# A change to a kernel

A Trainium2 kernel in Tile. Each change is traced through the code before it is run; then its result is given, and at the end why.

## The inputs

From the reference program:

~~~python
D_MODEL = 1024
BATCH = 1
SEQ = 1024
DEPTH = 2
N_A = DEPTH // 2
N_B = DEPTH - N_A
EXPAND = 2
A_WIDTH = EXPAND * D_MODEL
POOL_WINDOWS = (2, 4, 8, 16)
N_POOL_GROUPS = len(POOL_WINDOWS)
GROUP_WIDTH = A_WIDTH // N_POOL_GROUPS
HEAD_DIM = 64
N_HEADS = D_MODEL // HEAD_DIM
N_KV_HEADS = max(1, N_HEADS // 8)
GQA_GROUPS = N_HEADS // N_KV_HEADS
B_WIDTH = N_HEADS * HEAD_DIM
WINDOW = 128
BLOCK = 128
N_BUCKETS = 32
MAX_DISTANCE = 128
EPS = 1e-6
NEG_INF = -1e30
kernel_name = "yoco_pool_swa_sink_hybrid"
_drawn_inputs = setup_inputs
def setup_inputs(seed: int = 0) -> dict:
    key = jax.random.key(seed)
    ks = jax.random.split(key, 18)
    D, E, GW = D_MODEL, A_WIDTH, GROUP_WIDTH
    nrm = jax.random.normal
    f32 = jnp.float32
    return {
        "x": nrm(ks[0], (BATCH, SEQ, D), f32),
        "c": nrm(ks[1], (BATCH, D), f32),
        "norm_g": 1.0 + 0.05 * nrm(ks[2], (DEPTH, D), f32),
        "ada_w": 0.5 * D ** -0.5 * nrm(ks[3], (DEPTH, D, 3 * D), f32),
        "ada_b": 0.02 * nrm(ks[4], (DEPTH, 3 * D), f32),
        "a_w_in": D ** -0.5 * nrm(ks[5], (N_A, D, 2 * E), f32),
        "a_w_group": GW ** -0.5 * nrm(ks[6], (N_A, N_POOL_GROUPS, GW, GW), f32),
        "a_scale": 1.0 + 0.1 * nrm(ks[7], (N_A, E), f32),
        "a_w_out": E ** -0.5 * nrm(ks[8], (N_A, E, D), f32),
        "kv_norm_g": 1.0 + 0.05 * nrm(ks[9], (D,), f32),
        "kv_ada_w": 0.5 * D ** -0.5 * nrm(ks[10], (D, 2 * D), f32),
        "kv_ada_b": 0.02 * nrm(ks[11], (2 * D,), f32),
        "w_kv": D ** -0.5 * nrm(ks[12], (D, 2 * N_KV_HEADS * HEAD_DIM), f32),
        "b_w_in": D ** -0.5 * nrm(ks[13], (N_B, D, 2 * B_WIDTH), f32),
        "b_sinks": 0.5 * nrm(ks[14], (N_B, N_HEADS), f32),
        "b_w_out": B_WIDTH ** -0.5 * nrm(ks[15], (N_B, B_WIDTH, D), f32),
        "rel_bias": 0.5 * nrm(ks[16], (N_BUCKETS, N_HEADS), f32),
        "final_g": 1.0 + 0.05 * nrm(ks[17], (D,), f32),
    }
def setup_inputs(seed=0):
    import zlib
    import numpy as np
    out = dict(_drawn_inputs(seed))
    spreads = {}
    factors = {'norm_g': 3.9,
     'ada_b': 3.756,
     'a_scale': 2.896,
     'kv_norm_g': 8.0,
     'kv_ada_b': 8.0,
     'b_sinks': 64.0,
     'rel_bias': 3.267}
    for name, (base, spread) in spreads.items():
        noise = np.random.default_rng([zlib.crc32(name.encode()), seed]).standard_normal(out[name].shape)
        drawn = base * np.exp(spread * noise) if base else spread * noise
        out[name] = __import__('jax').numpy.asarray(drawn.astype(out[name].dtype))
    for name, factor in factors.items():
        out[name] = (out[name] * factor).astype(out[name].dtype)
    return out
~~~

## The kernel

This version passes the check below. Parts that the changes do not touch are left out, as marked.

~~~python
from contextlib import ExitStack
import numpy as np
import concourse.bacc as _bacc
import concourse.bass as bass
import concourse.tile as _tile
from concourse import mybir
from concourse.bass_utils import run_bass_kernel_spmd as _run
from concourse.masks import make_identity
from concourse._compat import with_exitstack
F32 = mybir.dt.float32
F32R = mybir.dt.float32r
AF = mybir.ActivationFunctionType
ALU = mybir.AluOpType
PSUM = bass.MemoryType.PSUM
P = 128
D = 1024
T = 1024
H = 512
KT = D // P
WINDOWS = (2, 4, 8, 16)
EPS = 1e-6
NEG = -1e30
PAD = 16
C_ADAB, C_NG, C_KVB, C_KVG, C_ASC, C_FG, C_SINK = 0, 48, 64, 80, 88, 104, 112
NPACK = 128
LAGS = (6.0, 6.0)
GAPS = (6.9, 6.9, 6.6, 6.6, 6.6, 6.6, 6.6, 6.6)
FIRST = 3.2
PREP = (2.6, 4.0, 2.5)
FINISH = (1.0, 0.5)
AFTER = (0.1, 0.8, 1.4)
STEP = (1.0, 1.75, 2.1)
LATE = 5
ADA = (0, 0, 0, 2, 4, 4, 4, 4, 4, 4, 1, 1, 1, 1, 0, 0)
STAGED = (0, 0, 0, 0, 0, 0, 1, 1, 2, 2, 1, 1, 1, 1, 1, 0)
ENDS = (0, 1, 3, 5, 7)
CONST_FILL = 44
SLOT_FILL = 32
@with_exitstack
def trunk(ctx, tc, xT, c, pack, ada_first, ada_rest, wu0_in, wg0_in, wa, wg, wao, wkv,
          wb, wbo, bias_in, outT):
    nc = tc.nc
    mm = nc.tensor.matmul
    cp = ctx.enter_context(tc.tile_pool(name="const", bufs=1))
    xp = ctx.enter_context(tc.tile_pool(name="xres", bufs=1))
    wp = ctx.enter_context(tc.tile_pool(name="wts", bufs=2))
    hp = ctx.enter_context(tc.tile_pool(name="hpool", bufs=8))
    sp = ctx.enter_context(tc.tile_pool(name="small", bufs=2))
    pp = ctx.enter_context(tc.tile_pool(name="psum", bufs=1, space=PSUM))
    kp = ctx.enter_context(tc.tile_pool(name="kept", bufs=1, space=bass.MemoryType.DRAM))
    BANKS = {"d": 4, "S": 2, "tp": 1, "o": 1}
    def bank(tag):
        return pp.tile([P, H], F32, tag=tag, name="ps_" + tag, bufs=BANKS[tag])
    pair_at = [1]
    def bank_pair():
        i = pair_at[0]
        pair_at[0] += 1
        return bank("d"), bank(("S", "tp", "S", "o")[i % 4])
    def half(q):
        return slice(q * H, (q + 1) * H)
    pk = cp.tile([P, NPACK], F32, name="pk")
    xt, xk = [], []
    def new_x():
        xt[:] = [xp.tile([P, 2, T], F32, tag="x", name="x", bufs=4) for _ in range(KT // 2)]
        xk[:] = [xt[k // 2][:, k % 2, :] for k in range(KT)]
    new_x()
    ident = cp.tile([P, P], F32, name="ident")
    make_identity(nc, ident)
    ones = cp.tile([P, 1], F32, name="ones")
    nc.vector.memset(ones, 1.0)
    invd = cp.tile([P, 1], F32, name="invd")
    nc.vector.memset(invd, 1.0 / D)
    mhalf = cp.tile([P, 8], F32, name="mhalf")
    nc.vector.memset(mhalf, -0.5)
    rcnt = cp.tile([P, 16], F32, name="rcnt")
    for i in range(16):
        nc.gpsimd.memset(rcnt[:, i:i + 1], float(np.float32(1.0) / np.float32(i + 1)))
    asch = cp.tile([P, 16], F32, name="asch")
    nsink = cp.tile([P, 16], F32, name="nsink")
    early = cp.tile([P, 1], F32, name="early")
    nc.scalar.activation(early, ones, AF.Exp)
    adac = cp.tile([P, 64], F32, name="adac")
    acol = cp.tile([P, 28], F32, name="acol")
    cp.tile([P, CONST_FILL], F32, name="fill")
    def split_w(raw):
        wh = wp.tile([P, 1024], F32R, tag="wh", name="wh")
        nc.scalar.copy(out=wh, in_=raw)
        wl = wp.tile([P, 1024], F32R, tag="wl", name="wl")
        nc.vector.tensor_sub(out=wl, in0=raw, in1=wh.bitcast(F32))
        return wh, wl
    def fetch(*srcs):
        r = []
        for src in srcs:
            r.append(wp.tile([P, 1024], F32, tag="raw", name="raw"))
            nc.sync.dma_start(r[-1], src)
        return r
    def load_w(src):
        return split_w(*fetch(src))
    kept_w, turns = {}, [0]
    def keep(key, hi, lo, queue=nc.sync):
        kept_w[key] = [kp.tile([P, 1024], F32, name="kw") for _ in range(2)]
        for dst, src in zip(kept_w[key], (hi, lo)):
            queue.dma_start(dst, src.bitcast(F32))
    def pair_tiles():
        tags = (("raw", "raw"), ("wh", "wl"), ("wh", "wl"))[turns[0] % 3]
        turns[0] += 1
        return [wp.tile([P, 1024], F32R, tag=t, name="w2") for t in tags]
    def rstd_stats(sq, n, more=None):
        st = bank("o")
        for i, t in enumerate((sq,) if more is None else (sq, more)):
            for j in range(n):
                mm(st[:, j:j + 1], t[:, j * P:(j + 1) * P], invd, start=i == 0 and j == 0,
                   stop=j == n - 1 and (i == 1 or more is None))
        v = sp.tile([P, 8], F32, tag="v", name="v")
        nc.vector.tensor_scalar_add(out=v[:, :n], in0=st[:, :n], scalar1=EPS)
        rs = sp.tile([P, 8], F32, tag="rs", name="rs")
        nc.gpsimd.tensor_tensor(out=rs[:, :n], in0=v[:, :n], in1=mhalf[:, :n], op=ALU.pow)
        return rs
    def rstd_spread(rs, n):
        bc = bank("tp")
        for j in range(n):
            mm(bc[:, j * P:(j + 1) * P], rs[:, j:j + 1].broadcast_to([P, P]), ident,
               start=True, stop=True)
        return bc
    def mod_h(xn, a, b, h):
        nc.scalar.activation(h, xn, AF.Identity, bias=b, scale=a)
    def mod_l(xn, a, b, h, l, f_eng=None, l_eng=None):
        if f_eng is nc.scalar:
            nc.scalar.activation(xn, xn, AF.Identity, bias=b, scale=a)
        else:
            nc.vector.tensor_scalar(out=xn, in0=xn, scalar1=a, scalar2=b,
                                    op0=ALU.mult, op1=ALU.add)
        (l_eng or nc.gpsimd).tensor_sub(out=l, in0=xn, in1=h.bitcast(F32))
    def split_mod(xn, a, b, h, l, f_eng=None):
        mod_h(xn, a, b, h)
        mod_l(xn, a, b, h, l, f_eng)
    def xn_tile(k, q, rb, xn=None):
        if xn is None:
            xn = sp.tile([P, H], F32, tag="xn", name="xn", bufs=5)
        nc.vector.tensor_mul(out=xn, in0=xk[k][:, half(q)], in1=rb)
        return xn
    sqh = [None, None]
    sq_t = {}
    def square_s(n, q):
        xs = xk[n][:, half(q)]
        if n == 0:
            sqh[q] = sp.tile([P, H], F32, tag="xn", name="sqh", bufs=5)
            nc.scalar.activation(sqh[q], xs, AF.Square)
        else:
            sq_t[n, q] = sp.tile([P, H], F32, tag="xn", name="sq", bufs=5)
            nc.scalar.activation(sq_t[n, q], xs, AF.Square)
    def square_a(n, q, add=None):
        if n:
            (add or nc.vector).tensor_add(out=sqh[q], in0=sqh[q], in1=sq_t.pop((n, q)))
    def square_add(n, q, add=None):
        square_s(n, q)
        square_a(n, q, add)
    def dense_mm(ps, w, off, acts, k, n):
        lh, ll = w[0][:, off + k * P:off + (k + 1) * P], w[1][:, off + k * P:off + (k + 1) * P]
        mm(ps, lh, acts(k, 0), start=k == 0, stop=False)
        mm(ps, lh, acts(k, 1), start=False, stop=False)
        mm(ps, ll, acts(k, 0), start=False, stop=k == n - 1)
    def passes(ps, w, off, acts, n, start=True, stop=True):
        for k in range(n):
            lh = w[0][:, off + k * P:off + (k + 1) * P]
            ll = w[1][:, off + k * P:off + (k + 1) * P]
            for s, (lhs, hl) in enumerate(((lh, 0), (lh, 1), (ll, 0))):
                for q, p in ps:
                    mm(p, lhs, acts(k, hl, q), start=start and k == 0 and s == 0,
                       stop=stop and k == n - 1 and s == 2)
    with ExitStack() as sa:
        ap = sa.enter_context(tc.tile_pool(name="apool", bufs=1))
        def tmp():
            return ap.tile([P, 2 * PAD + T], F32, tag="tmp", name="tmp", bufs=3)[:, :PAD + T]
        def unit(name, dtype=F32R, shape=(P, 2, 2, H)):
            return ap.tile(list(shape), dtype, tag="h", name=name, bufs=6)
        slots_at = []
        def slot(name):
            if not slots_at:
                slots_at.append(ap.tile([P, SLOT_FILL], F32, name="fill2"))
            return ap.tile([P, 2, H], F32R, tag="wo", name=name, bufs=4)
        dp = sa.enter_context(tc.tile_pool(name="dram", bufs=1, space=bass.MemoryType.DRAM))
        first_t = unit("first", F32, (P, 2, T))
        cact = ap.tile([P, T], F32, name="cact")
        nc.scalar.dma_start(cact[0:1, :], c)
        def ada_dot(raw, ca, col, bcol):
            nc.vector.tensor_tensor_reduce(
                out=raw, in0=raw, in1=ca, scale=0.5, scalar=pk[:, bcol:bcol + 1],
                op0=ALU.mult, op1=ALU.add, accum_out=adac[:, col:col + 1])
        rest_cols = ([(16 + i, C_ADAB + 16 + i) for i in range(8)]
                     + [(48 + i, C_KVB + i) for i in range(16)]
                     + [(24 + i, C_ADAB + 24 + i) for i in range(24)])
        rest_at = [0]
        def ada_step():
            if rest_at[0] < len(rest_cols):
                i = rest_at[0]
                raw = tmp()[:, :T]
                nc.sync.dma_start(raw, ada_rest[i])
                ada_dot(raw, cact, *rest_cols[i])
                rest_at[0] += 1
        def mod_scale(dst, sc, g, n=8):
            nc.vector.scalar_tensor_tensor(
                out=acol[:, dst:dst + n], in0=adac[:, sc:sc + n], scalar=1.0,
                in1=pk[:, g:g + n], op0=ALU.add, op1=ALU.mult)
        wgr = unit("wgr", F32, (P, 4, H))
        wgs = [hp.tile([P, 4, H], F32R, tag="h", name="wgs") for _ in range(2)]
        wus, w0 = [], [unit("w0") for _ in range(4)]
        second_t = ap.tile([P, 2, T], F32, tag="szu", name="second", bufs=1)
# ... lines 209 to 213 left out
        def fetch_c(ci, parts=(slice(0, T),)):
            nc.sync.dma_start(wgr[:, ci, :], wg0_in[ci])
            raws[ci] = wp.tile([P, 1024], F32, tag="raw", name="raw")
            for cols in parts:
                nc.sync.dma_start(raws[ci][:, cols], wu0_in[ci, :, cols])
        def fetch_x(q, ks):
            for k in ks:
                nc.sync.dma_start(xk[k][:, half(q)], xT[k * P:(k + 1) * P, half(q)])
        def fetch_ada(k):
            ads[k] = [wp.tile([P, T], F32, tag=t, name="ad") for t in ("wh", "wl")]
            for i in range(2):
                last = nc.sync.dma_start(ads[k][i], ada_first[k, :, i, :]).ins
            return last
        def split_wg(ci):
            nc.scalar.copy(out=wgs[0][:, ci, :], in_=wgr[:, ci, :])
            nc.gpsimd.tensor_sub(out=wgs[1][:, ci, :], in0=wgr[:, ci, :],
                                 in1=wgs[0][:, ci, :].bitcast(F32))
        def split_wu(ci, cols=slice(0, T)):
            if len(wus) <= ci:
                wus.append(hp.tile([P, 2, T], F32R, tag="h", name="wu"))
            w = wus[ci]
            nc.scalar.copy(out=w[:, 0, cols], in_=raws[ci][:, cols])
            nc.vector.tensor_sub(out=w[:, 1, cols], in0=raws[ci][:, cols],
                                 in1=w[:, 0, cols].bitcast(F32))
        def join_mm(m, ps, ci, passes=(0, 1, 2)):
            for s in passes:
                a, b = ((0, 0), (0, 1), (1, 0))[s]
                mm(ps, wus[ci][:, a, m * P:(m + 1) * P], wgs[b][:, ci, :],
                   start=ci == 0 and s == 0, stop=ci == 3 and s == 2)
        def joined_h(*ms):
            for m in ms:
                nc.scalar.copy(out=w0[m // 2][:, m % 2, 0, :], in_=jb[m])
        def joined_l(*ms):
            for m in ms:
                w = w0[m // 2][:, m % 2]
                nc.vector.tensor_sub(out=w[:, 1, :], in0=jb[m], in1=w[:, 0, :].bitcast(F32))
        def dots(k, i, gain=True):
            ada_dot(ads[k][i], cact, 8 * i + k, C_ADAB + 8 * i + k)
            if i and gain:
                gain_col(k)
        def gain_col(k):
            g = pk[:, C_NG + k:C_NG + k + 1]
            nc.scalar.activation(acol[:, k:k + 1], adac[:, 8 + k:9 + k], AF.Identity,
                                 bias=g, scale=g)
        blk, blk_k = {}, {}
        def block(k, q):
            c, i = k // 4, k % 4
            if (q, c) == (1, 0):
                if (k, q) not in blk_k:
                    t = slot("a21")
                    blk_k[k, q] = t[:, 0, :], t[:, 1, :]
            elif (k, q) not in blk_k:
                if (q, c, i // 2) not in blk:
                    blk[q, c, i // 2] = hp.tile([P, 2, 2, H], F32R, tag="h", name="ha")
                t = blk[q, c, i // 2]
                blk_k[k, q] = t[:, i % 2, 0, :], t[:, i % 2, 1, :]
            return blk_k[k, q]
        def first_parts(k, q):
            return (acol[:, k:k + 1], adac[:, k:k + 1], *block(k, q))
        def first_f(k, q):
            return xk[k][:, half(q)]
        def first_h(k, q):
            a, b, h, _ = first_parts(k, q)
            nc.vector.scalar_tensor_tensor(out=first_f(k, q), in0=first_f(k, q), scalar=a,
                                           in1=rbs[q], op0=ALU.mult, op1=ALU.mult)
            nc.scalar.activation(h, first_f(k, q), AF.Identity, bias=b, scale=1.0)
        def first_l(k, q):
            _, b, h, l = first_parts(k, q)
            nc.vector.scalar_tensor_tensor(out=l, in0=first_f(k, q), scalar=b,
                                           in1=h.bitcast(F32), op0=ALU.add, op1=ALU.subtract)
        psu = {}
        def first_mm(k, q, passes=(0, 1, 2)):
            if k == 0 and 0 in passes:
                for i in range(4):
                    psu[i, q] = bank(("d", ("tp", "o", "S", "S")[i])[q])
            order = [(s, i) for s in passes for i in range(4)]
            if (k, q) == (KT - 1, 1):
                order.sort(key=lambda e: e[1])
            for s, i in order:
                w, hl = ((0, 0), (1, 0), (0, 1))[s]
                mm(psu[i, q], w0[k // 2][:, k % 2, w, i * P:(i + 1) * P], block(k, q)[hl],
                   start=k == 0 and s == 0, stop=k == KT - 1 and s == 2)
        sq2 = [[t[:, 1, half(i)] for i in range(2)] for t in (first_t, second_t)]
        sqs = {}
        def squares(q, *ks):
            for n in ks:
                if n < 2:
                    sqs[n, q] = sq2[q][n]
                elif n % 2 == 0:
                    t = tmp()
                    sqs[n, q], sqs[n + 1, q] = t[:, half(0)], t[:, half(1)]
                nc.scalar.activation(sqs[n, q], xk[n][:, half(q)], AF.Square)
        def adds(q, *ks):
            for n in ks:
                s = sq2[q][n % 2]
                nc.vector.tensor_add(out=s, in0=s, in1=sqs[n, q])
        def fold(q):
            nc.vector.tensor_add(out=sq2[q][0], in0=sq2[q][0], in1=sq2[q][1])
            return sq2[q][0]
        ET = mybir.EngineType
        with tc.manual_schedule(engines={ET.PE, ET.Activation, ET.DVE, ET.Pool, ET.SP}):
            fetch_c(0, (half(0), half(1)))
            nc.sync.dma_start(pk, pack)
# ... lines 317 to 325 left out
            def warm(n):
                for _ in range(n):
                    mm(warm_bank[:, :P], ident, ident, start=True, stop=True)
            def join_all(ci, ms=range(6), s=(0, 1, 2)):
                for m in ms:
                    join_mm(m, jb[m], ci, s)
# ... lines 332 to 408 left out
            for k in (4, 1, 5, 2, 6, 3, 7):
                if k == 3:
                    first_raw = fetch(wa[16])
                if k != 4:
                    last_load = fetch_ada(k)
# ... lines 414 to 425 left out
        last = [next(i for i in reversed(traced) if i.engine == e)
                for e in (ET.Activation, ET.DVE, ET.Pool)] + [last_load]
        ring = [0]
        def next_bank():
            i = ring[0]
            ring[0] += 1
            return bank(("d", "tp", "d", "o", "d", "S", "d", "S")[i % 8])
        def gemm_full(w, off, acts, n):
            ps = next_bank(), next_bank()
            passes(list(enumerate(ps)), w, off, acts, n)
            return ps
        def shifted(name="u"):
            u = tmp()
            nc.gpsimd.memset(u[:, 0:PAD], 0.0)
            return u
        def pooled(g, u):
# ... lines 442 to 448 left out
            fix = ap.tile([P, 16], F32, tag="fix", name="fix", bufs=2)
# ... lines 450 to 459 left out
        def pool_split(g, ct, u):
            cur = pooled(g, u)
            p = pts[ct] = xp.tile([P, 2, T], F32R, tag="x", name="p", bufs=4)
            nc.scalar.copy(out=p[:, 0, :], in_=cur)
            nc.vector.tensor_sub(out=p[:, 1, :], in0=cur, in1=p[:, 0, :].bitcast(F32))
        sums_t = [[], [], [], []]
        def sum_part(i, j, hl):
            return sums_t[i][j // 2][:, j % 2, hl, :]
        def block_sums(j):
            if j % 2 == 0:
                for i in range(4):
                    sums_t[i].append(hp.tile([P, 2, 2, H], F32R, tag="h", name="hs") if i == 0
# ... lines 472 to 489 left out
        def weight_blocks(raws):
            ws = [None] * 7
            def new(i):
                t = (wp.tile([P, 2, H], F32R, tag=("wh", "wl")[i in (1, 5)], name="ws")
                     if i in (0, 1, 4, 5) else slot("ws"))
                ws[i] = t
            for i in (0, 1, 2, 6, 3, 4, 5):
                new(i)
            full = lambda: sp.tile([P, H], F32, tag="xn", name="tw", bufs=5)
            b11, b21 = raws[0][:, half(0)], raws[0][:, half(1)]
            b12, b22 = raws[1][:, half(0)], raws[1][:, half(1)]
            def split(i, src):
                nc.scalar.copy(out=ws[i][:, 0, :], in_=src)
                nc.vector.tensor_sub(out=ws[i][:, 1, :], in0=src, in1=ws[i][:, 0, :].bitcast(F32))
            def diff(a, b):
                t = full()
                nc.vector.tensor_sub(out=t, in0=a, in1=b)
                return t
# ... lines 508 to 516 left out
            split(6, t4)
            return ws
        def product(ps, w, acts, start):
            for k in range(4):
                lh, ll = w[:, 0, k * P:(k + 1) * P], w[:, 1, k * P:(k + 1) * P]
                for s, (lhs, hl) in enumerate(((lh, 0), (lh, 1), (ll, 0))):
                    mm(ps, lhs, acts(k, hl), start=start and k == 0 and s == 0,
                       stop=k == 3 and s == 2, skip_group_check=True)
        def pair_products(ws, evac):
            b_acts = lambda q, c: lambda k, hl: block(4 * c + k, q)[hl]
            s_acts = lambda i: lambda k, hl: sum_part(i, k, hl)
            def seed(src):
                ps = next_bank()
                with tc.high_priority():
                    nc.scalar.copy(out=ps, in_=src)
                return ps
            a, e = next_bank(), next_bank()
            product(a, ws[0], b_acts(0, 0), True)
            b = seed(a)
            product(e, ws[1], s_acts(0), True)
            p5 = sp.tile([P, H], F32, tag="xn", name="p5", bufs=5)
            with tc.high_priority():
                nc.scalar.copy(out=p5, in_=e)
            product(a, ws[2], s_acts(1), False)
            c = seed(a)
            product(b, ws[3], b_acts(0, 1), False)
            evac(0, 0, b, None)
            product(a, ws[4], s_acts(2), False)
            d = seed(a)
            evac(1, 1, a, p5)
            product(c, ws[5], s_acts(3), False)
            evac(1, 0, c, p5)
            product(d, ws[6], b_acts(1, 1), False)
            evac(0, 1, d, None)
        def take_u(u, q, ps, more):
            dst = u[:, PAD + q * H:PAD + (q + 1) * H]
            if more is None:
                nc.scalar.copy(out=dst, in_=ps)
            else:
                nc.vector.tensor_add(out=dst, in0=ps, in1=more)
        def take_z(sz, q, ps, more):
            if more is not None:
                nc.vector.tensor_add(out=ps, in0=ps, in1=more)
            nc.scalar.activation(sz[:, half(q)], ps, AF.Tanh, scale=0.5)
            nc.vector.scalar_tensor_tensor(
                out=sz[:, half(q)], in0=sz[:, half(q)], scalar=1.0, in1=ps,
                op0=ALU.add, op1=ALU.mult)
        def residual(n, q, ps, col):
            xs = xk[n][:, half(q)]
            nc.vector.scalar_tensor_tensor(out=xs, in0=ps, scalar=adac[:, col + n:col + n + 1],
                                           in1=xs, op0=ALU.mult, op1=ALU.add)
        kept_g = [dp.tile([P, T], F32, name=f"kept_g{i}") for i in range(14)]
        kept_y = [dp.tile([P, T], F32, name=f"kept_y{i}") for i in range(4)]
        z_acts = lambda k, hl, q: block(k, q)[hl]
        def gated(i, ys, sz):
            gf = tmp()[:, :T] if ys[1] is None else ys[1]
            for q in range(2):
                nc.vector.scalar_tensor_tensor(
                    out=gf[:, half(q)], in0=ys[0][q], scalar=asch[:, i:i + 1],
                    in1=sz[:, half(q)], op0=ALU.mult, op1=ALU.mult)
            if i < 14:
                nc.sync.dma_start(kept_g[i], gf)
            return gf
        def sz_tile():
            return ap.tile([P, 2, T], F32, tag="szu", name="sz", bufs=1)
        def pool_first(i):
            u = shifted()
            for q in range(2):
                take_u(u, q, psu[i, q], None)
            nc.sync.dma_start(kept_y[i], pooled(0, u))
        gate_tiles = [None]
        def first_gate(d, w):
            ps = gemm_full(w, 0, z_acts, KT)
            if d % 2 == 0:
                gate_tiles[0] = sz_tile()
            sz = gate_tiles[0][:, d % 2, :]
            for q in range(2):
                take_z(sz, q, ps[q], None)
            y = tmp()[:, :T]
            nc.sync.dma_start(y, kept_y[d])
            gated(d, ([y[:, half(q)] for q in range(2)], y), sz)
        def plain_u(g, ct, w):
            ps = gemm_full(w, 0, z_acts, KT)
            u = shifted()
            for q in range(2):
                take_u(u, q, ps[q], None)
            pool_split(g, ct, u)
        def pair_w(kind, g, j):
            if kind == "Y":
                return load_w(wg[g, j])
            t = (16 if kind == "Z" else 0) + 4 * g + 2 * j
            return weight_blocks(fetch(wa[t], wa[t + 1]))
        steps = [("U", 1, 1)]
        for g in range(1, 4):
            if g > 1:
                steps += [("U", g, 0), ("U", g, 1)]
            steps += [("Z", g, 0), ("Y", g, 0), ("Z", g, 1), ("Y", g, 1)]
        with ExitStack() as after:
            for ins in last:
                after.enter_context(tc.issue_after(ins))
            with tc.manual_schedule(engines={ET.PE, ET.Activation, ET.DVE, ET.Pool}):
                w = split_w(*first_raw)
                pool_first(0)
                pool_first(1)
                for d in range(4):
                    nxt = load_w(wa[16 + d + 1] if d < 3 else wa[4])
                    if d in (1, 2):
                        pool_first(d + 1)
                    block_sums(d)
                    first_gate(d, w)
                    w = nxt
                nxt = load_w(wa[5])
                plain_u(1, 0, w)
                plain_u(1, 1, nxt)
        g_parts, g_units = {}, {}
        def split_g(k, raws):
            if k % 2 == 0:
                g_units[0] = hp.tile([P, 2, 2, H], F32R, tag="h", name="gh")
                if k < 12:
                    g_units[1] = unit("gh")
                elif k == 12:
                    g_units[1] = ap.tile([P, 2, 2, H], F32R, tag="szu", name="gh", bufs=1)
            for q in range(2):
                t = slot("gh") if q == 1 and k >= 14 else g_units[q][:, k % 2]
                g_parts[k, q] = t[:, 0, :], t[:, 1, :]
                nc.scalar.copy(out=t[:, 0, :], in_=raws[q])
                nc.vector.tensor_sub(out=t[:, 1, :], in0=raws[q], in1=t[:, 0, :].bitcast(F32))
        def gather(*ks):
            for k in ks:
                if k % 2 or k in (4, 6):
                    raws = [sp.tile([P, H], F32, tag="xn", name="gr", bufs=5) for _ in range(2)]
                    for q in range(2):
                        nc.sync.dma_start(raws[q], kept_g[k][:, half(q)])
                else:
                    raw = tmp()[:, :T]
                    nc.sync.dma_start(raw, kept_g[k])
                    raws = [raw[:, half(q)] for q in range(2)]
                split_g(k, raws)
        def again_x(*ks):
            for k in ks:
                for q in range(2):
                    nc.sync.dma_start(xk[k][:, half(q)], xT[k * P:(k + 1) * P, half(q)])
        with tc.manual_schedule(engines={ET.PE}):
            nxt = pair_w(*steps[0])
            for i, (kind, g, j) in enumerate(steps):
                w, nxt = nxt, pair_w(*steps[i + 1]) if i + 1 < len(steps) else None
                if kind == "U":
                    parts = []
                    pair_products(w, lambda *args: parts.append(args))
                    for t in (1, 0):
                        u = shifted()
                        for tt, q, ps, more in parts:
                            if tt == t:
                                take_u(u, q, ps, more)
                        pool_split(g, 2 * j + t, u)
                elif kind == "Z":
                    gate_tiles[0] = sz = sz_tile()
                    pair_products(w, lambda t, q, ps, more: take_z(sz[:, t, :], q, ps, more))
                    for _ in range(5 * j if g < 3 else 0):
                        ada_step()
                    if (g, j) == (3, 1):
                        gather(0, 1, 2, 3)
                else:
                    for t in range(2):
                        ps = gemm_full(w, t * 512, lambda k, hl, q: pts[k][:, hl, half(q)], 4)
                        gf = gated(4 * g + 2 * j + t, (ps, None), gate_tiles[0][:, t, :])
                        if (g, j) == (3, 1):
                            split_g(14 + t, [gf[:, half(q)] for q in range(2)])
                    for _ in range(2 if g < 3 else 0):
                        ada_step()
            def half_w(n, hf):
                return load_w(wao[n, hf])
            def g_acts(hf):
                return lambda k, hl, q: g_parts[8 * hf + k, q][hl]
            order = ([(0, 0), (1, 0), (0, 1), (1, 1)]
                     + [(n, hf) for n in range(2, KT) for hf in range(2)])
            ws, outs = {}, {}
            staged = [1, 8, 9, 2, 3, 10, 11, 4, 5, 12, 13]
            stage_hi = []
            def stage():
                i = staged.pop(0)
                raw = tmp()[:, :1024]
                nc.gpsimd.dma_start(raw, wb[i])
                hi = stage_hi[len(staged) % 2].rearrange("p a c -> p (a c)")
                nc.scalar.copy(out=hi, in_=raw)
                lo = raw.bitcast(F32R)
                nc.vector.tensor_sub(out=lo, in0=raw, in1=hi.bitcast(F32))
                keep(("b", i), hi, lo, nc.gpsimd)
            ws[0, 0] = half_w(0, 0)
            gather(4, 5, 6, 7)
            for i, (n, hf) in enumerate(order):
                if i + 1 < len(order):
                    ws[order[i + 1]] = half_w(*order[i + 1])
                if i == 0:
                    gather(8, 9)
                    new_x()
                    again_x(0)
                    gather(10, 11, 12, 13)
                elif i < 8:
                    again_x(i)
                qs = (0, 1) if n < LATE else (0,)
                if hf == 0:
                    outs[n] = [next_bank() for _ in qs]
                passes([(q, outs[n][q]) for q in qs], ws[n, hf], 0, g_acts(hf), KT,
                       hf == 0, hf == 1)
                for _ in range(ADA[i]):
                    ada_step()
                if STAGED[i] and not stage_hi:
                    stage_hi += [slot("stage") for _ in range(2)]
                for _ in range(STAGED[i]):
                    stage()
                if hf == 1:
                    for q in qs:
                        residual(n, q, outs[n][q], 16)
                    for q in qs:
                        square_add(n, q)
            assert rest_at[0] == len(rest_cols) and not staged
            mod_scale(8, 56, C_KVG)
            mod_scale(16, 32, C_NG + 8)
        late = list(range(LATE, KT))[::-1]
        def last_chunk(i):
            n, c = late[i // 4], i % 4
            if c == 0:
                got[n] = bank(("S", "d")[i // 4 % 2])
            passes([(1, got[n])], ws[n, c // 2], (c % 2) * 512,
                   lambda k, hl, q: g_parts[4 * c + k, q][hl], 4, c == 0, c == 3)
        class Modulated:
            act = False
            def __init__(self, q, rb, a0, shift):
                self.q, self.rb, self.a0, self.shift, self.tiles = q, rb, a0, shift, []
                self.xn = {}
            def fold_h(self, k, f):
                if k % 2 == 0:
                    self.tiles.append(hp.tile([P, 2, 2, H], F32R, tag="h", name="hm"))
                a, b, h = self.args(k)
                self.xn[k] = f
                nc.vector.scalar_tensor_tensor(out=f, in0=xk[k][:, half(self.q)], scalar=a,
                                               in1=self.rb, op0=ALU.mult, op1=ALU.mult)
                nc.scalar.activation(h, f, AF.Identity, bias=b, scale=1.0)
            def fold_l(self, k):
                _, b, h = self.args(k)
                nc.vector.scalar_tensor_tensor(
                    out=self.tiles[k // 2][:, k % 2, 1, :], in0=self.xn.pop(k), scalar=b,
                    in1=h.bitcast(F32), op0=ALU.add, op1=ALU.subtract)
            def step(self, k):
                self.step_h(k)
                self.step_l(k)
            def args(self, k):
                a, b = self.a0 + k, self.shift + k
                return acol[:, a:a + 1], adac[:, b:b + 1], self.tiles[k // 2][:, k % 2, 0, :]
            def step_h(self, k, xn=None):
                if k % 2 == 0:
                    self.tiles.append(hp.tile([P, 2, 2, H], F32R, tag="h", name="hm"))
                self.xn[k] = xn_tile(k, self.q, self.rb, xn)
                mod_h(self.xn[k], *self.args(k))
            def step_l(self, k, l_eng=None):
                mod_l(self.xn.pop(k), *self.args(k), self.tiles[k // 2][:, k % 2, 1, :],
                      nc.scalar if self.act else None,
                      l_eng)
            def __call__(self, k, i, q=0):
                return self.tiles[k // 2][:, k % 2, i, :]
        rb = slot("rb")[:, 0, :].bitcast(F32)
        hk0 = Modulated(0, rb, 8, 48)
        h10 = Modulated(0, rb, 16, 24)
        got = {}
        plan = []
        def at(t, f, *args):
            plan.append((t, len(plan), f, args))
        def put(k, f, *args):
            got[k] = f(*args)
        def step_h(m, k):
            if k % 2 == 0:
                got["xn"] = tmp()
            m.fold_h(k, got["xn"][:, half(k % 2)])
        def get_raw(key, src):
            lraw[key] = fetch(src)[0]
        def take_h(key):
            w = (ws if isinstance(key, tuple) else got)[key] = [
                wp.tile([P, 1024], F32R, tag=t, name=t) for t in ("wh", "wl")]
            nc.scalar.copy(out=w[0], in_=lraw[key])
        def take_l(key):
            w = (ws if isinstance(key, tuple) else got)[key]
            nc.vector.tensor_sub(out=w[1], in0=lraw.pop(key), in1=w[0].bitcast(F32))
            if key in again:
                keep(again[key], *w)
        lraw = {}
        again = {"wk": ("kv", 0), "wv": ("kv", 1), "wq": ("b", 0)}
        NT = 12 * 0.2157
        nl = 4 * len(late)
        weights = ([((n, hf), wao[n, hf]) for n in late[1:] for hf in range(2)]
                   + [("wk", wkv[0]), ("wv", wkv[1]), ("wq", wb[0])])
        for i, (key, src) in enumerate(weights):
            t = NT * 2 * (i + 1)
            at(t - 4 * NT + 1.31 if i > 1 else -1.0, get_raw, key, src)
            at(t + 0.05, take_h, key)
            at(t + 1.3, take_l, key)
        for i in range(nl):
            at(NT * i, last_chunk, i)
            if i % 4 == 3:
                t, n = NT * (i + 1), late[i // 4]
                at(t + AFTER[0], lambda n: residual(n, 1, got[n], 16), n)
                at(t + AFTER[1], square_s, n, 1)
                at(t + AFTER[2], square_a, n, 1)
        at(NT - 0.01, lambda: put("st", rstd_stats, sqh[0], 4))
        at(2 * NT - 0.01, lambda: nc.scalar.copy(out=rb, in_=rstd_spread(got["st"], 4)))
        for i in range(16):
            m = (hk0, h10)[i // 8]
            t = 2 * NT + STEP[0] + STEP[1] * i
            at(t, step_h, m, i % 8)
            at(t + STEP[2], m.fold_l, i % 8)
        for j, w in enumerate(("wk", "wv")):
            for k in range(KT):
                def kv_mm(j, k, w):
                    if k == 0:
                        got["ps" + w] = bank("d")
                    dense_mm(got["ps" + w], got[w], 0, hk0, k, KT)
                at(NT * nl + NT * 2 * j + NT / 4 * k, kv_mm, j, k, w)
        with tc.manual_schedule(engines={ET.PE, ET.Activation, ET.DVE, ET.Pool}):
            for _, _, f, args in sorted(plan, key=lambda e: e[:2]):
                f(*args)
    bp = ctx.enter_context(tc.tile_pool(name="bpool", bufs=1))
    bias = bp.tile([P, 16, P], F32, name="bias")
    nc.scalar.dma_start(bias, bias_in)
    tri = bp.tile([P, 2, P], mybir.dt.int8, name="tri")
# ... lines 841 to 843 left out
    KH = [bp.tile([P, T], F32R, name=f"KH{i}") for i in range(2)]
    KL = [bp.tile([P, T], F32R, name=f"KL{i}") for i in range(2)]
    VS = bp.tile([P, 16, 2, 64], F32R, name="VS")
    KSTEP = 3 * 0.2133
    def gemm_steps(w, off, acts, n, done, cols=H):
        ps = bank("d")[:, :cols]
        for k in range(n):
            dense_mm(ps, w, off, acts, k, n)
            yield KSTEP * cols / H
        done(ps)
    def keys(q, hk, ps=None):
        def done(ps):
            cols = half(q)
            for kv in range(2):
                a, b = slice(kv * 64, kv * 64 + 64), slice((1 - kv) * 64, (1 - kv) * 64 + 64)
                nc.scalar.copy(out=KH[kv][a, cols], in_=ps[a, :])
                nc.scalar.copy(out=KH[kv][b, cols], in_=ps[a, :])
                hs = KH[kv][a, cols].bitcast(F32)
                nc.vector.tensor_sub(out=KL[kv][a, cols], in0=ps[a, :], in1=hs)
                nc.vector.tensor_sub(out=KL[kv][b, cols], in0=ps[a, :], in1=hs)
        if ps is not None:
            return done(ps)
        return ("kv", 0), lambda w: gemm_steps(w, 0, hk, KT, done)
    vts = {}
    def values(q, hk, ps=None):
        def done(ps):
            vts[q] = bp.tile([P, H], F32, tag="ol", name="vt", bufs=1)
            nc.scalar.copy(out=vts[q], in_=ps)
        if ps is not None:
            return done(ps)
        return ("kv", 1), lambda w: gemm_steps(w, 0, hk, KT, done)
    def values_split(q):
        def run(w):
            ps = bank("d")
            for j in range(4):
                nc.tensor.transpose(ps[:, j * P:(j + 1) * P], vts[q][:, j * P:(j + 1) * P], ident)
            pv = ps.rearrange("p (s c) -> p s c", c=64)
            vh, vl = VS[:, q * 8:q * 8 + 8, 0, :], VS[:, q * 8:q * 8 + 8, 1, :]
            nc.scalar.copy(out=vh, in_=pv)
            nc.vector.tensor_sub(out=vl, in0=pv, in1=vh.bitcast(F32))
            yield 0.43
        return None, run
    qts, szs = {}, {}
    def queries(q, r, j, h1):
        def run(w):
            if j == 0:
                pool, tag, bufs = (bp, "q2", 2) if r < 2 else (hp, "h", 8)
                qts[q, r] = pool.tile([P, 2, 2, H], F32R, tag=tag, name="qt", bufs=bufs)
            qt = qts[q, r]
            def done(ps):
                for e in range(2):
                    a, b = slice(e * 64, e * 64 + 64), slice((1 - e) * 64, (1 - e) * 64 + 64)
                    nc.scalar.activation(qt[a, j, e, :], ps[a, :], AF.Copy, scale=0.125)
                    nc.vector.scalar_tensor_tensor(
                        out=qt[b, j, e, :], in0=ps[a, :], scalar=0.125,
                        in1=qt[a, j, e, :].bitcast(F32), op0=ALU.mult, op1=ALU.subtract)
            yield from gemm_steps(w, 0, h1, KT, done)
        return ("b", 2 * r + j), run
    def gates(q, r, j, h1):
        def run(w):
            if j == 0:
                szs[q, r, "tile"] = bp.tile([P, 2, H], F32, tag="szb", name="szb", bufs=2)
            sz = szs[q, r, "tile"]
            def done(ps):
                nc.scalar.activation(sz[:, j, :], ps, AF.Tanh, scale=0.5)
                nc.vector.scalar_tensor_tensor(out=sz[:, j, :], in0=sz[:, j, :], scalar=1.0,
                                               in1=ps, op0=ALU.add, op1=ALU.mult)
                if j == 1:
                    szs[q, r] = sz
            yield from gemm_steps(w, 0, h1, KT, done)
        return ("b", 8 + 2 * r + j), run
    done_blocks = set()
    def attend(q, r, b):
# ... lines 917 to 919 left out
        pt = bp.tile([P, 4, P + 8], F32, tag="P", name="pt", bufs=2)
        nc.gpsimd.tensor_copy(out=pt[:, :, P:P + 1],
                              in_=nsink[:, 4 * r:4 * r + 4].unsqueeze(2))
        nm = sp.tile([P, 4], F32, tag="nm", name="nm")
        den = sp.tile([P, 4], F32, tag="den", name="den")
# ... lines 925 to 954 left out
        cur = bp.tile([P, 2, H], F32R, tag="ph", name="cur", bufs=2)
# ... lines 956 to 958 left out
        if b:
            prev = bp.tile([P, 2, H], F32R, tag="pp", name="prev", bufs=1)
# ... lines 961 to 968 left out
        yield LAGS[1]
        while (q, r) not in szs:
            yield KSTEP
        sz = szs[q, r]
        o = bank("o")
        for x, (blk, ph) in enumerate(parts):
            v = VS[:, 2 * blk + kv].rearrange("p x c -> p (x c)")
            mm(o, v, ph[:, 0], start=x == 0, stop=False)
            mm(o, v, ph[:, 1], start=False, stop=x == len(parts) - 1)
        ol = bp.tile([P, H], F32, tag="ol", name="ol", bufs=1)
        nc.scalar.activation(ol[0:64, :], o[64:128, :], AF.Copy, scale=0.5)
        of = bp.tile([P, 2 * P], F32, tag="of", name="of", bufs=1)
# ... lines 981 to 985 left out
        of = of.rearrange("p (j c) -> p j c", c=P)
# ... lines 987 to 991 left out
    def out_part(q, part, n2):
        def run(w):
            acts = lambda k, i: qts[q, 2 * part + k // 2][:, k % 2, i, :]
            for i in range(2):
                n = 2 * n2 + i
                def done(ps):
                    residual(n, q, ps, 40)
                    if part == 1:
                        square_add(n, q, nc.gpsimd)
                yield from gemm_steps(w, i * 512, acts, 4, done)
        return ("o", part, n2), run
    def bare(f):
        def run(w):
            f()
            yield 0.1
        return None, run
    state = {}
    sqq = {}
    def out_quarter(c, n2):
        def run(w):
            acts = lambda k, i: qts[1, 2 + k // 2][:, k % 2, i, c * 256:(c + 1) * 256]
            for i in range(2):
                n = 2 * n2 + i
                xs = xk[n][:, H + c * 256:H + (c + 1) * 256]
                def done(ps):
# ... lines 1017 to 1019 left out
                    if n == 0:
                        sqq[c] = bp.tile([P, 2, 256], F32, tag="ol" if c else "rb1",
# ... lines 1022 to 1025 left out
                    else:
                        nc.scalar.activation(sq[:, 1, :], xs, AF.Square)
                        if n < KT - 1:
                            nc.vector.tensor_add(out=sq[:, 0, :], in0=sq[:, 0, :],
                                                 in1=sq[:, 1, :])
# ... lines 1031 to 1034 left out
    def load_any(key):
        stays = key[0] == "o" and key[1] == 1
        if stays:
            t = hp.tile([P, 2, T], F32R, tag="h", name="wo")
            w = t[:, 0, :], t[:, 1, :]
            last_w.append(w)
        else:
            w = pair_tiles()
# ... lines 1043 to 1045 left out
        else:
            raw = bp.tile([P, 1024], F32, tag="raw1", name="raw1", bufs=2)
            nc.sync.dma_start(raw, (wb if key[0] == "b" else wbo)[key[1:]])
            nc.scalar.copy(out=w[0], in_=raw)
            nc.vector.tensor_sub(out=w[1], in0=raw, in1=w[0].bitcast(F32))
            if not stays:
                keep(key, *w)
        return w
    def stats_quarter(c):
        def f():
            state["rs"] = rstd_stats(sqq[c][:, 0, :], 2, sqq[c][:, 1, :])
        return bare(f)
    def finish(t0, n, gap):
        ts = slice(t0, t0 + n * P)
        def gen():
            bc = rstd_spread(state["rs"], n)[:, :n * P]
            if gap:
                rb = sp.tile([P, H], F32, tag="xn", name="rbf", bufs=5)
                nc.scalar.copy(out=rb[:, :n * P], in_=bc)
                bc = rb[:, :n * P]
            k0 = 0
            for k in range(KT):
                xs = xk[k][:, ts]
                if n == 4:
# ... lines 1070 to 1079 left out
        def f():
            if gap:
                push(clock[0], gen())
            else:
                for _ in gen():
                    pass
        return bare(f)
    def stats(q):
        def f():
            state["rs"] = rstd_stats(sqh[q], 4)
        return bare(f)
    def norm_second():
        state["rb"] = bp.tile([P, H], F32, tag="rb1", name="rb1", bufs=1)
        nc.scalar.copy(out=state["rb"], in_=rstd_spread(state["rs"], 4))
# ... lines 1094 to 1098 left out
    def push(t, gen):
        events.append((t, len(done_events), gen))
        done_events.append(0)
        events.sort(key=lambda e: e[:2])
    done_events = []
    def advance():
        t, _, gen = events.pop(0)
        lag = next(gen, None)
        if lag is not None:
            push(max(clock[0], t) + lag, gen)
    def start(q, r, gap):
        def f():
            t = max(clock[0] + FIRST, last_start[0] + gap)
            for b in range(4):
                push(t + gap * b, attend(q, r, 4 * q + b))
            last_start[0] = t + gap * 3
        return bare(f)
    def prepare(m, ks, gap):
        def gen():
            if m.rb is None:
                m.rb, m.act = state["rb"], True
            for k in ks:
                m.step(k)
                yield gap
        return bare(lambda: push(clock[0], gen()))
    def ready(q, part):
        def f():
            need = {(q, r, 4 * q + b) for r in (2 * part, 2 * part + 1) for b in range(4)}
            while not need <= done_blocks:
                advance()
        return bare(f)
    def project(q, r, h1, gap, after_first=()):
        return [queries(q, r, 0, h1), *after_first, queries(q, r, 1, h1), start(q, r, gap),
                gates(q, r, 0, h1), gates(q, r, 1, h1)]
    def project_out(q, part):
        return [ready(q, part)] + [out_part(q, part, n2) for n2 in range(4)]
    keys(0, hk0, got["pswk"])
    values(0, hk0, got["pswv"])
    specs = [
# ... lines 1138 to 1153 left out
        project_out(1, 0)[4],
        ready(1, 1),
        *[out_quarter(0, n2) for n2 in range(4)],
        out_quarter(1, 0), stats_quarter(0), out_quarter(1, 1), finish(H, 2, FINISH[1]),
        out_quarter(1, 2), out_quarter(1, 3),
        stats_quarter(1), finish(H + 256, 2, 0),
    ]
    with tc.manual_schedule(engines={mybir.EngineType.PE}):
        srcs = [i for i, sp_ in enumerate(specs) if sp_[0] is not None]
        loaded = {srcs[0]: got["wq"], srcs[1]: load_any(specs[srcs[1]][0])}
        for i, (src, run) in enumerate(specs):
            if src is not None:
                nxt = srcs.index(i) + 2
                if nxt < len(srcs):
                    loaded[srcs[nxt]] = load_any(specs[srcs[nxt]][0])
            for cost in run(loaded.pop(i, None)):
                clock[0] += cost
                while events and events[0][0] <= clock[0]:
                    advance()
        while events:
            advance()
def t5_slot_buckets():
    n = (np.arange(128)[:, None] - np.arange(128)[None, :]) % 128
    large = 16 + (np.log(np.maximum(n, 1) / 16) / np.log(128 / 16) * 16).astype(np.int32)
    return np.where(n < 16, n, np.minimum(large, 31)).astype(np.int32)
def kernel(x, c, norm_g, ada_w, ada_b, a_w_in, a_w_group, a_scale, a_w_out,
# ... lines 1180 to 1184 left out
    def cols(v):
        return v.reshape(-1, P).T
    pack = ct(np.concatenate([
        cols(ada_b), cols(norm_g), cols(f(kv_ada_b)), cols(f(kv_norm_g)), cols(f(a_scale)),
        cols(f(final_g)), np.repeat(f(b_sinks).reshape(1, 16), P, axis=0)], axis=1))
    at0 = ada_w[0].T.reshape(3, KT, P, D)
    at1 = ada_w[1].T.reshape(24, P, D)
    kvt = f(kv_ada_w).T.reshape(16, P, D)
    w_in, w_g, w_o = f(a_w_in)[0], f(a_w_group)[0], f(a_w_out)[0]
    ntile = lambda w: w.reshape(w.shape[0] // P, P, w.shape[1] // P, P).transpose(2, 1, 0, 3)
    arrays = dict(
# ... lines 1196 to 1203 left out
        wg=ct(w_g.reshape(4, 4, P, 2, 2, P).transpose(0, 3, 2, 4, 1, 5)).reshape(4, 2, P, 1024),
        wao=ct(w_o.reshape(2, 8, P, 8, P).transpose(3, 0, 2, 1, 4)).reshape(8, 2, P, 1024),
        wkv=ct(ntile(f(w_kv))).reshape(2, P, 1024),
        wb=ct(ntile(f(b_w_in)[0])).reshape(16, P, 1024),
# ... lines 1208 to 1213 left out
    aps = [nc.dram_tensor(k, a.shape, mybir.dt.from_np(a.dtype), kind="ExternalInput").ap()
           for k, a in arrays.items()]
    out = nc.dram_tensor("out", (D, T), F32, kind="ExternalOutput").ap()
    with _tile.TileContext(nc) as tc:
        trunk(tc, *aps, out)
    if not nc.is_finalized():
        nc.finalize()
    r = _run(nc, [arrays], core_ids=[0])
    return ct(r.results[0]["out"].T).reshape(1, T, D)
~~~

## The check

Each version is built for the chip and then run in the instruction-level simulator with its race detector on. The run must end, and the outputs must be finite and agree with the reference within bounds. A version can fail by a data race, a semaphore race, a deadlock, NaN or inf, wrong values, a read of memory that it has not written, or a refusal by the build. The simulator fills memory that was never written with NaN and refuses most reads of bytes that still belong to an earlier tile. Tile gives a tile its slot at its first write; tiles of one tag take their slots in the order in which the code first writes them, while other ready work may be reordered; a deadlock over slots is found when the kernel is built.

## Change 1, to the kernel above

~~~diff
--- before.py
+++ after.py
@@ -32,7 +32,8 @@
 STEP = (1.0, 1.75, 2.1)
 LATE = 5
 ADA = (0, 0, 0, 2, 4, 4, 4, 4, 4, 4, 1, 1, 1, 1, 0, 0)
-STAGED = (0, 0, 0, 0, 0, 0, 1, 1, 2, 2, 1, 1, 1, 1, 1, 0)
+BESIDE = 6
+STAGED = (0, 0, 0, 0, 0, 0, 1, 2, 2, 1, 1, 1, 1, 1, 1, 0)
 ENDS = (0, 1, 3, 5, 7)
 CONST_FILL = 44
 SLOT_FILL = 32
@@ -692,44 +693,61 @@
                      + [(n, hf) for n in range(2, KT) for hf in range(2)])
             ws, outs = {}, {}
             staged = [1, 8, 9, 2, 3, 10, 11, 4, 5, 12, 13]
-            stage_hi = []
-            def stage():
+            def stage_load():
                 i = staged.pop(0)
                 raw = tmp()[:, :1024]
                 nc.gpsimd.dma_start(raw, wb[i])
-                hi = stage_hi[len(staged) % 2].rearrange("p a c -> p (a c)")
+                return i, raw, stage_hi[len(staged) % 2].rearrange("p a c -> p (a c)")
+            def stage_split(i, raw, hi):
                 nc.scalar.copy(out=hi, in_=raw)
                 lo = raw.bitcast(F32R)
                 nc.vector.tensor_sub(out=lo, in0=raw, in1=hi.bitcast(F32))
                 keep(("b", i), hi, lo, nc.gpsimd)
             ws[0, 0] = half_w(0, 0)
             gather(4, 5, 6, 7)
-            for i, (n, hf) in enumerate(order):
-                if i + 1 < len(order):
-                    ws[order[i + 1]] = half_w(*order[i + 1])
+            def out_half(i):
+                n, hf = order[i]
+                qs = (0, 1) if n < LATE else (0,)
+                if hf == 0:
+                    outs[n] = [next_bank() for _ in qs]
+                passes([(q, outs[n][q]) for q in qs], ws[n, hf], 0, g_acts(hf), KT,
+                       hf == 0, hf == 1)
+                if hf == 1:
+                    for q in qs:
+                        residual(n, q, outs[n][q], 16)
+                    for q in qs:
+                        square_add(n, q)
+            for i in range(BESIDE):
+                ws[order[i + 1]] = half_w(*order[i + 1])
                 if i == 0:
                     gather(8, 9)
                     new_x()
                     again_x(0)
                     gather(10, 11, 12, 13)
-                elif i < 8:
+                else:
                     again_x(i)
-                qs = (0, 1) if n < LATE else (0,)
-                if hf == 0:
-                    outs[n] = [next_bank() for _ in qs]
-                passes([(q, outs[n][q]) for q in qs], ws[n, hf], 0, g_acts(hf), KT,
-                       hf == 0, hf == 1)
                 for _ in range(ADA[i]):
                     ada_step()
-                if STAGED[i] and not stage_hi:
-                    stage_hi += [slot("stage") for _ in range(2)]
-                for _ in range(STAGED[i]):
-                    stage()
-                if hf == 1:
-                    for q in qs:
-                        residual(n, q, outs[n][q], 16)
-                    for q in qs:
-                        square_add(n, q)
+                out_half(i)
+        with tc.manual_schedule(engines={ET.PE, ET.Activation, ET.DVE, ET.Pool, ET.SP}):
+            stage_hi = [slot("stage") for _ in range(2)]
+            raw = fetch(wao[order[BESIDE + 1]])
+            loaded = []
+            for i in range(BESIDE, len(order)):
+                if i + 1 < len(order):
+                    ws[order[i + 1]] = split_w(*raw)
+                if i + 2 < len(order):
+                    raw = fetch(wao[order[i + 2]])
+                if i < KT:
+                    again_x(i)
+                for r in loaded:
+                    stage_split(*r)
+                for _ in range(ADA[i]):
+                    ada_step()
+                loaded = [stage_load() for _ in range(STAGED[i])]
+                out_half(i)
+            for r in loaded:
+                stage_split(*r)
             assert rest_at[0] == len(rest_cols) and not staged
             mod_scale(8, 56, C_KVG)
             mod_scale(16, 32, C_NG + 8)
~~~

### Trace

1. The hunks in order.
 - Constants: `BESIDE = 6` is new, and `STAGED` has its 2s moved from indices 8 and 9 to 7 and 8.
 - `stage()` becomes `stage_load` (tag "tmp", a gpsimd DMA) and `stage_split` (a "wo" slot, scalar, vector, two gpsimd DMAs). `stage_hi` is now assigned later.
 - The loop body becomes `out_half(i)` (PSUM ring, "xn" tiles). Trips 0 to 5 stay in the PE-only block, with ada steps now ahead of the matmuls.
 - Trips 6 to 15 move to a block that fixes the order of PE, Activation, DVE, Pool and SP. Weights are fetched one trip earlier ("raw"), and staged blocks are split one trip after their load.

2. Counts. New `STAGED` sums to 1+2+2+1+1+1+1+1+1 = 11, and `staged` has 11 entries, so `not staged` holds. `ADA` is unchanged: 2 + 6·4 + 4·1 = 30. The Z steps give 5 for each of g = 1, 2 (10), and the Y steps 2 for each of four (8). That makes 48, against `rest_cols` 8+16+24 = 48. All ADA indices are still visited, 0 to 5 in the first loop and 6 to 15 in the second.

3. Is every weight half loaded once? First loop: `ws[0, 0]` beforehand, then `order[i + 1]` for i = 0..5, so order[1] to order[6]. Before the second loop, `raw = fetch(wao[order[7]])`. Trip 6 splits it into `ws[order[7]]` and fetches order[8]. Trip 10 splits order[11] and fetches order[12]. Trip 13 splits order[14] and fetches order[15]; trip 14 splits order[15] and fetches nothing; trip 15 does neither. `fetch` returns a list, so `split_w(*raw)` receives one tile. `wao[order[k]]` indexes with the tuple (n, hf), as `half_w` did. No matmul meets a missing or wrong key.

4. Can "raw" (2 slots) or "wh"/"wl" (2 each) jam under the fixed order? Before trip 6, raw(order[7]) is held, and raw(order[6]) was consumed by its split at trip 5. Trip 6 consumes raw(7), then fetches raw(8); at most two are in use. The wh of order[7] needs the slot of order[5], whose last reader is `out_half(5)`, earlier in code on PE. In trip 10, wh(11) needs wh(9), last read in `out_half(9)`. After trip 15, order[14] and order[15] = (7,0), (7,1) remain for `last_chunk`, the same survivors as before. SP may stall on fetch(8) until split(7) has read its raw, but that split awaits only its own load, earlier on SP, and PE work already traced, so nothing it needs sits behind the stalled DMA.

5. Can "tmp" (3 slots) jam, now that a staged raw outlives its trip? Trip 6: four ada tiles, each with DMA and `ada_dot` at once; then load A, held through `out_half(6)`. Trip 7: `stage_split(A)` with its `keep` comes first, then four ada tiles, then loads B and C. Trip 8: B and C are split and kept before its four ada tiles, then D, E. Trip 9: D, E are split, then four ada tiles and one load. Trip 14 loads the last; trip 15 splits it, and the final `for r in loaded` sees an empty list because `STAGED[15]` is 0. At every first write, each earlier "tmp" tile that must leave has all its accessors earlier in code. No wait points forward.

6. Do the Pool and DVE orders make a cycle with SP? Pool holds load A; keep A hi, lo; loads B, C; keeps B, C. Load B may wait for a slot freed by an `ada_dot` of trip 7 on DVE. That dot waits for its SP DMA and for the earlier split on DVE, which needs Activation's copy of A, which needs load A, earlier on Pool. Every edge points back in code order. `square_add` uses its default vector engine here, so Pool has no further work in the loop. The cycle is ruled out by code order.

7. `stage_hi`: after the pops the list lengths are 10, 9, 8, ..., 0, so the two slots alternate; trip 7's pair gets different slots. The third write to a slot overwrites bytes that a `keep` DMA reads. A DMA is finished only at its completion semaphore, as the Trainium skill's DMA page says, so issue order alone would not protect this. The tiles are allocated through `slot`, and the copy is an ordinary tracked write, so Tile orders it behind the DMA. Tag "wo" has 4 slots: two for the gh tiles of k = 14, 15 with q = 1, two for stage. `rb = slot("rb")` is written afterwards, when both stage tiles have had their last `keep`. This closes without a space change.

8. x tiles. `new_x()` and `again_x(0)` stay at trip 0, after `gather(8, 9)`. `else: again_x(i)` covers 1 to 5; `if i < KT` covers 6 and 7. xt[3] is first written in trip 6, after xt[0] to xt[2] in tag order. The slot it takes belonged to a p tile last read in the Y steps, earlier on PE. Row 6 is first used in residual(6) at trip 13 and row 7 at trip 15, after their DMAs. Nothing is read unwritten.

9. PSUM and "xn". `next_bank` is called in the same sequence: two for n = 0..4, one for n = 5..7. For each n the evacuation `residual` follows the hf = 1 passes. The first four trips open outs[0] and outs[1] together and close both by trip 3; the block boundary at 6 falls between n = 2 and n = 3, so no accumulation group straddles it. `square_s` takes one "xn" tile and `square_a` consumes it at once, beside the two long-lived `sqh`; 3 of 5 slots.

10. Does moving ada ahead of `out_half`, or the tail inside the block, change values? `residual` reads adac columns 16 to 23, the first eight of `rest_cols`, filled in the Z and Y steps. `mod_scale(8, 56, ...)` reads 56..63 and `mod_scale(16, 32, ...)` 32..39, traced after all 48 steps, and both stay last on DVE. Splits use the same expressions, with `lo = raw.bitcast(F32R)` in place.

11. Names: `stage_load` reads `stage_hi` only when called in the second block, after `stage_hi = [slot("stage") ...]`. `raw`, `r` and `loaded` at trunk level do not clash with printed nested functions, which bind their own; `loaded` is rebound before its later use. `ET` is defined and includes SP in an earlier block.

12. Boundary between the blocks: no `issue_after` ties them. The first loop's Activation, DVE, Pool and SP work is freely ordered, while the second is chained. Could a chain head grab a slot that older code needs? First writes within a tag follow code order, so the older tile gets its slot first.

13. Left-out lines (`block_sums`, `weight_blocks`, `load_any`, `attend` in part) are untouched and supply no verdict here.

14. Weighing: no fault was found. The riskiest new access is the staged raw in "tmp" held across `out_half` with four ada tiles coming next; it closes on `for r in loaded: stage_split(*r)` standing before the ada steps. The remaining doubt is the fixed SP order against the slot allocator. The forecast is that the check passes.

Verdict before the run: it passes the check (chance of passing: 87 in 100).

### Result

The version passed the check.

## Why change 1 passed

A near version deadlocked:

~~~text
DeadlockException: Deadlock detected!
Tile tmp_3941 (needed by I-3942, InstDMACopy from kernel.py::199) is waiting for a slot of tag 'tmp' (without tag= or offset=, a tile's tag is its name) of pool 'apool' (bufs=3); all of that tag's slots are held by tmp_3865, tmp_3937, tmp_3939.
If the tiles on a line above must be live at the same time, raise bufs= for their tag or give some of them another tag.
  line 1237, in kernel: with _tile.TileContext(nc) as tc:
~~~

From that version to this one:

~~~diff
--- before.py
+++ after.py
@@ -741,11 +741,9 @@
                 if i < KT:
                     again_x(i)
-                ready, loaded = loaded, []
-                for _ in range(STAGED[i]):
-                    loaded.append(stage_load())
+                for r in loaded:
+                    stage_split(*r)
                 for _ in range(ADA[i]):
                     ada_step()
-                for r in ready:
-                    stage_split(*r)
+                loaded = [stage_load() for _ in range(STAGED[i])]
                 out_half(i)
             for r in loaded:
~~~

The tightest place is pool tag "tmp", with `bufs=3`, now that a staged raw outlives its trip. In this version `for r in loaded: stage_split(*r)` stands before `ada_step()`, and the new loads come after the ada steps.

At trip 7 the block loaded at trip 6 (`STAGED[6]` is 1) is split and kept first. Its slot can then be freed by work that is already ahead in code. The four ada tiles follow, and the two new loads come last.

The near version loaded first and split the old blocks last. At trip 7 that is one old raw plus two new ones, so all three slots are held. The first ada tile must then wait for the old raw. That raw's `tensor_sub` stands behind `ada_dot` in the fixed DVE order, and the dot waits for that ada tile's DMA.

The message fits this count: three holders, one old (tmp_3865) and two adjacent (tmp_3937, tmp_3939), with an InstDMACopy waiting for tmp_3941. That copy is the one in `ada_step`: the message gives kernel.py::199, and `nc.sync.dma_start(raw, ada_rest[i])` is line 198 of the first kernel, one line lower once `BESIDE = 6` is added.

The rule comes from the message (a tile waits while all of its tag's slots are held) and from the code's fixed engine order.

On a chip. No chip run of this version is shown, and a pass in the simulator leaves that open.

The trace in hindsight. The forecast was right. Step 5 decided it, with step 6 showing that no edge points forward and step 14 naming the line. The near version's message bears out steps 5 and 14; step 6 is borne out by the pass.

Step 7 is false in one count: "The third write to a slot overwrites bytes that a `keep` DMA reads". With two slots alternating, the second write to a slot, made for the third staged block, already does so. Its conclusion still holds.

Step 4 names the wrong split in "SP may stall on fetch(8) until split(7) has read its raw". With two "raw" slots, fetch(8) needs the slot of raw(6), which split(6) at trip 5 frees; split(7) frees the slot for fetch(9). Its conclusion holds too, since that split also stands earlier in code.

Recounted and correct: 11 staged blocks, 30 + 10 + 8 = 48 ada steps, and the trip numbers of steps 3, 8 and 9.

Step 12 leaned on the slot order rule alone; the pass settles that doubt and the SP order doubt of step 14 for the build.

To carry over. When a load is moved a trip ahead of its use in a block with fixed engine order, count the tag's live tiles at each later first write, and check that the oldest tile's last reader stands earlier in code than the write that needs its slot.
